# A change to a kernel

A Trainium2 kernel in raw Bass. Each change is traced through the code before it is run; then its result is given, and at the end why.

## The inputs

From the reference program:

~~~python
D_MODEL = 1024
BATCH = 1
SEQ = 256
DEPTH = 2
D_MIX = D_MODEL
D_A = D_MIX // 4
H_A = 4
HD_A = D_A // H_A
CHUNK = 128
D_B = D_MIX // 2
H_B = 4
DH_B = D_B // (2 * H_B)
D_C = D_MIX // 4
G_C = 4
GD_C = D_C // G_C
POOL_WINDOWS = (2, 4, 8, 16)
D_IN = 2 * D_A + 3 * D_B + D_C
Q_BLOCK = 128
NUM_BUCKETS = 32
MAX_EXACT = NUM_BUCKETS // 2
MAX_DISTANCE = 128
D_FF = 2816
N_EXPERTS = 8
TOP_K = 2
D_FF_EXPERT = 3584
N_DENSE = (DEPTH + 1) // 2
N_MOE = DEPTH // 2
ALPHA = (2 * DEPTH) ** 0.25
BETA = (8 * DEPTH) ** -0.25
EPS = 1e-5
F32 = jnp.float32
BRANCH_W = D_MODEL // 2
N_BRANCH = 3
NSA_HEADS = 8
NSA_GROUPS = 2
NSA_HPG = NSA_HEADS // NSA_GROUPS
NSA_DH = BRANCH_W // NSA_HEADS
NSA_KV = NSA_GROUPS * NSA_DH
CMP_BLOCK = 32
CMP_STRIDE = 16
CMP_HIDDEN = 2 * NSA_DH
SEL_BLOCK = 64
SEL_TOPK = 8
WINDOW = 512
RET_HEADS = 4
RET_DV = BRANCH_W // RET_HEADS
RET_DK = RET_DV // 2
RET_CHUNK = 128
ROPE_BASE = 10000.0
CONV_CH = BRANCH_W
CONV_WIDTH = 31
REL_BUCKETS = 32
def setup_inputs(seed=0):
    out = dict(first_inputs(seed))
    for name, value in second_inputs(seed + 1).items():
        if name != "x":
            out[name + "_2"] = value
    return out
def setup_inputs(seed=0):
    import zlib
    import numpy as np
    out = dict(_drawn_inputs(seed))
    spreads = {}
    factors = {'gmlp_bs': 6.241,
     'diff_subln_g': 4.886,
     'cmp_pe_k_2': 3.604,
     'ret_gn_2': 2.932,
     'conv_b_2': 2.988,
     'conv_ln_b_2': 6.472}
    for name, (base, spread) in spreads.items():
        noise = np.random.default_rng([zlib.crc32(name.encode()), seed]).standard_normal(out[name].shape)
        drawn = base * np.exp(spread * noise) if base else spread * noise
        out[name] = jnp.asarray(drawn.astype(out[name].dtype))
    for name, factor in factors.items():
        out[name] = (out[name] * factor).astype(out[name].dtype)
    return out
~~~

## The kernel

This version passes the check below. Parts that the changes do not touch are left out, as marked.

~~~python
import math
import numpy as np
import concourse.bass as bass
from concourse import mybir
from contextlib import ExitStack
F32 = mybir.dt.float32
F32R = mybir.dt.float32r
I32 = mybir.dt.int32
U32 = mybir.dt.uint32
ALU = mybir.AluOpType
ACT = mybir.ActivationFunctionType
AX = mybir.AxisListType
P = 128
SEQ, D = 256, 1024
TB = SEQ // P
KC = D // P
DEPTH = 2
HEADS1, DH1 = 4, 64
D_FF, N_EXP, D_FFE = 2816, 8, 3584
# ... lines 20 to 22 left out
CMP_BLOCK, CMP_STRIDE = 32, 16
N_CMP = SEQ // CMP_STRIDE - CMP_BLOCK // CMP_STRIDE + 1
D_FF2 = 4096
BUCKETS, MAX_DIST = 32, 128
# ... lines 27 to 33 left out
EXPERT_COLS, EXPERT_UNITS, EXPERT_HIGHS = 2048, 9, 4
EXPERT_OWN = 7
# ... lines 36 to 45 stand in the diff
          (3352, 512)] + [(3864 + 512 * i, 512) for i in range(6)]
FF_PARTS = [[(c, min(512, D_FF - c)) for c in range(a, min(a + 1536, D_FF), 512)] for a in (0, 1536)]
FF2_PARTS = [[(c, 512) for c in range(a, a + 2048, 512)] for a in (0, 2048)]
MOE_TILES = D_FFE // 512
# ... lines 50 to 56 left out
    return sum([narrow_units([t for t in part for _ in range(matrices)])
                + wide_units(sum(width for _, width in part)) for part in parts], [])
# ... lines 59 to 84 left out
STREAM1 = IN1 + OUT1 + FF1 + IN1 + OUT1
# ... lines 86 to 92 left out
        self.slot, self.free, self.loads, self.last = [], [], [], [-1] * len(spans)
# ... lines 94 to 112 left out
class Tally:
    def __init__(self):
        self.n = 0
    def take(self, k=1):
        self.n += k
        return self.n - k
class Signals:
    def __init__(self, sem, suffix=""):
# ... lines 121 to 123 left out
        self.unit_done = sem("unit_done" + suffix)
        self.tile_full = sem("tile_full" + suffix)
# ... lines 126 to 134 left out
class Counts:
    def __init__(self):
        self.unit, self.split, self.tile, self.full = Tally(), Tally(), Tally(), Tally()
# ... lines 138 to 144 stand in the diff
GAIN_ROW, GAIN_AFTER = [0, 0, 0, 0, 2, 0, 1, 2, 0], [None, 0, 1, 2, None, 4, 4, 4, 5]
EXPERT_CHUNKS, EXPERT_ROWS = EXPERT_COLS // 512, EXPERT_COLS // D
TILE_UNITS, BACK_UNITS = KC // EXPERT_CHUNKS, D_FFE // P // EXPERT_ROWS
MOE_UNITS = 2 * MOE_TILES * TILE_UNITS + BACK_UNITS
PAIRS, PAIR_UNITS = MOE_TILES // 2, 2 * TILE_UNITS
PAIRED, FIRST_UNITS = 2 * PAIRS * PAIR_UNITS, 2 * MOE_TILES * TILE_UNITS
assert FIRST_UNITS == 2 * BACK_UNITS
LAST_TILE = MOE_TILES - 1
TAIL_AT, SCATTER_AT, GATES_AT = 1, (3, 5), 7
# ... lines 154 to 170 left out
def few(r):
    return r % 2 == 1 or r >= N_EXP
# ... lines 173 to 179 stand in the diff
    at, cols = lot[0:2]
    first = at - cols if at < 2 * FEW else at
    return slice(first, first + P)
def gather_columns(lots_):
# ... lines 184 to 192 stand in the diff
    if s > N_EXP:
        return [(s - 1, m) for m in range(MOE_UNITS)]
    units = []
    for i in range(FIRST_UNITS):
        if s < N_EXP:
            units.append((s, i))
# ... lines 199 to 204 stand in the diff
    if i == FIRST_UNITS - 1:
        return [BACK_UNITS - 1]
# ... lines 207 to 209 left out
def first_place(r, i):
    if r == LARGE:
        m, k = divmod(i % (2 * TILE_UNITS), TILE_UNITS)
        return [i // (2 * TILE_UNITS)], m, k, [m]
    if i < PAIRED:
        pair, at = divmod(i, 2 * PAIR_UNITS)
        m, k = divmod(at, PAIR_UNITS)
# ... lines 217 to 223 stand in the diff
    return gathers(r) and r < N_EXP - 1
def turned_after(r, i):
# ... lines 226 to 229 left out
    return [i // 4 - 2, i // 4 - 1] if i >= 9 and i % 8 == 1 else []
def adds_up(r):
# ... lines 232 to 241 stand in the diff
    return added_after(r, i - 2) + (added_after(r, i - 1) if i == FIRST_UNITS - 1 else [])
def gather_at(r):
    return LARGE_GATHER_AT if r == LARGE else ADDED_GATHER_AT if adds_up(r) else GATHER_AT
# ... lines 245 to 255 stand in the diff
        if s == N_EXP - 1:
            eng.wait_ge(routed, 2)
# ... lines 258 to 271 left out
def build(nc, A, out):
    ctx = ExitStack()
    with ctx:
        def sb(name, shape, dt=F32, where=ctx):
            return where.enter_context(nc.sbuf_tensor(name, shape, dt))
# ... lines 277 to 280 left out
        def sem(name):
            return ctx.enter_context(nc.semaphore(name))
        units_, units_low = shared("units", [P, (UNITS + 1) * 1024])
        high_ = sb("high", [P, HIGHS * 1024], F32R)
        def part(v, i, cols=1024):
# ... lines 286 to 293 left out
        zbuf, zparts = shared("zbuf", [P, 8192])
# ... lines 295 to 299 left out
        gbuf, gparts = shared("gbuf", [P, 5120])
# ... lines 301 to 312 left out
        gain, gain_parts = shared("gain", [P, 3, D])
        bias2, bias2_parts = shared("bias2", [P, NSA_H, SEQ])
        consts = sb("consts_sb", [P, 768 + NSA_H])
        ident, triu, before, iota = (consts[:, i * P:(i + 1) * P] for i in range(4))
# ... lines 317 to 370 left out
        gathered_many = [act_t[i][:, 0:4, :].rearrange("p c (h n) -> p (c h) n", h=2) for i in range(2)]
        gathered_few = [params_parts[:, i * 1024:(i + 1) * 1024].rearrange("p (c n) -> p c n", n=P)
# ... lines 373 to 378 stand in the diff
            at, width = lot[0] - columns.start, columns.stop - columns.start
            return bank[:, 0:2 * width].rearrange("p (i n) -> p i n", i=2)[:, :, at:at + lot[1]]
        def pairs_of(bank):
            return bank[:, :].rearrange("p (k n c) -> p k c n", c=EXPERT_ROWS, n=P)
        def in_order(v):
            return v.rearrange("p (k c n) -> p k c n", c=EXPERT_ROWS, n=P)
        x_parts = [x_high, x_low]
        sel_parts = sc_parts[:, :, :, :].rearrange("p b m n -> p b (m n)")
# ... lines 387 to 389 left out
        gate_many, gate_large, gate_one = (small[:, 60 + i:61 + i] for i in range(3))
# ... lines 391 to 393 left out
        hide_t = [zparts[:, i * 4096:i * 4096 + D_FFE].rearrange("p (c n) -> p c n", n=CAP) for i in range(2)]
        raw_few = [gbuf[:, a:a + 1024].rearrange("p (i n) -> p i n", i=2) for a in (0, 2048)]
# ... lines 396 to 399 left out
        order_of = plain[:, 0:280].rearrange("p (i k e) -> p i k e", k=N_EXP - 1, e=N_EXP)
        order_is = plain[:, 320:376].rearrange("p (k e) -> p k e", e=N_EXP)
# ... lines 402 to 421 stand in the diff
        def silu_of(r, t):
            return hs_e[:, (t + (r == LARGE)) % 2, :]
        caps = scratch[:, 0:16].rearrange("p (m e) -> p m e", m=2)
        over_cap = scratch[:, 16:32].rearrange("p (m e) -> p m e", m=2)
        sums = [scratch[:, a:a + 24] for a in (32, 56)]
# ... lines 427 to 490 left out
        tiles = [ctx.enter_context(nc.psum_tensor(f"tile{i}", [P, 512], F32)) for i in range(4)]
        aux = [ctx.enter_context(nc.psum_tensor(f"aux{i}", [P, 512], F32)) for i in range(4)]
        spare, banks_of_out = aux[2:4], tiles + aux[0:2]
# ... lines 494 to 497 left out
        S = Signals(sem)
# ... lines 499 to 534 left out
        ye_ready = sem("ye_ready")
        order_ready = sem("order_ready")
        spare_full = sem("spare_full")
# ... lines 538 to 543 stand in the diff
        scale_ready = sem("scale_ready")
# ... lines 545 to 561 left out
        def expert_unit(sig_, n):
            return n - len(STREAM1) if sig_ is S else -1
        def slot(sig_, n):
            m = expert_unit(sig_, n)
            if m >= 0:
                k = EXPERTS.slot[m]
                return expert_ring[k], expert_lows[k], expert_loaded[k], EXPERTS.loads[m]
            where, raw, low = (RAW1, ring1, lows1) if sig_ is S else (RAW2, ring, lows)
            k = where.slot[n]
            return raw[k], low[k], sig_.unit_loaded[k], where.loads[n]
# ... lines 572 to 595 left out
                 + [("norm_final_2", None, None)])
# ... lines 597 to 602 stand in the diff
            C = Counts()
            def unit(sig_, dst, src, n=None):
# ... lines 605 to 612 left out
                sp.dma_start(dst(memory), src).then_inc(loaded, 16)
# ... lines 614 to 765 left out
        def _(pe):
            C = Counts()
            SG = [S]
# ... lines 769 to 953 left out
            for l in range(DEPTH):
# ... lines 955 to 1075 left out
                else:
# ... lines 1077 to 1100 left out
                    for to, parts in enumerate([[(before_r, 0)], [(ones_r, 0), (before_r, 1)], [(ones_r, 0), (ones_r, 1)]]):
                        for i, (m, b) in enumerate(parts):
                            mm = nc.tensor.matmul(bank[:, to * 8:to * 8 + 8], m, mask[:, b, :],
# ... lines 1104 to 1117 stand in the diff
                        wait(pe, spare_evac[n % 2], n // 2)
                        return spare[n % 2]
                    def spare_done(*name):
# ... lines 1121 to 1133 stand in the diff
                            rows_, col = stationary(lot), lot[2]
                            for b in range(TB):
                                nc.tensor.transpose(bank[:, b * P:(b + 1) * P], sel[:, b, rows_], ident)
                            for b in range(TB):
                                weights = (gate_of if r == 0 else gates)[:, b, col:col + 1]
                                mm = nc.tensor.matmul(bank[:, SEQ:SEQ + 1], sel[:, b, rows_], weights,
                                                      start=(b == 0), stop=(b == TB - 1))
                            mm.then_inc(spare_full, 1)
# ... lines 1142 to 1156 left out
                    def turn_tile(r, t):
                        if not few(r):
# ... lines 1159 to 1163 left out
                            mm.then_inc(spare_full, 1)
                        if few(r) and not adds_up(r):
                            raws_of(r, t)
                            bank = spare_bank("folded", r, t)
                            for m in range(2):
                                for c in range(4):
                                    at = m * 4 * FEW + c * FEW
                                    mm = nc.tensor.matmul(bank[:, at:at + FEW], raw_of(r, t, m)[:, c * P:(c + 1) * P],
# ... lines 1172 to 1179 stand in the diff
                            bank = spare_bank("raw", r, t, m)
                            for c in range(4):
                                at = slice(c * P, (c + 1) * P)
                                mm = nc.tensor.transpose(bank[:, at], raw_of(r, t, m)[:, at], ident)
                            mm.then_inc(spare_full, 1)
                    held, gated_before, last_spare = {}, C.gated.n, []
                    def take_bank(n, taken_out, value):
                        if n in held:
                            pe.wait_ge(*held[n])
                        held[n] = taken_out, value
# ... lines 1190 to 1196 stand in the diff
                                if few(r):
                                    take_bank(bank, raw_ready, C.raws.take() + 1)
                                elif m == 0:
# ... lines 1200 to 1207 stand in the diff
                        for t, bank in enumerate(banks):
                            for c in range(2 if paired else EXPERT_CHUNKS):
                                if paired:
                                    at_k, row_, at = 2 * k + c, c, slice(t * 512, (t + 1) * 512)
                                else:
                                    at_k, row_ = EXPERT_CHUNKS * k + c, c // 2
                                    at = slice((c % 2) * 512, (c % 2 + 1) * 512)
                                start, stop = at_k == 0, at_k == KC - 1
                                if few(r):
                                    mm = products_few(tiles[bank], both[:, at_k, :], high[:, row_, at], low[:, row_, at],
                                                      start, stop)
# ... lines 1219 to 1254 stand in the diff
                                chunk = EXPERT_ROWS * k + c
                                start, stop = chunk == 0, chunk == D_FFE // P - 1
# ... lines 1257 to 1262 left out
                            if last and h == 0:
                                mm.then_inc(S.tile_full, 1)
                        mm.then_inc(S.unit_done, 1)
                    def first_matrices(r, back, late):
                        arrived = C.aux.n - 4
                        for i in range(FIRST_UNITS):
                            if r == 0 and i < 4:
                                evacuated_to(arrived + i + 1)
# ... lines 1271 to 1278 stand in the diff
                            if i == TAIL_AT and back is not None:
                                turn_tile(back, LAST_TILE)
# ... lines 1281 to 1286 left out
                            for t in turned_after(r, i):
                                turn_tile(r, t)
# ... lines 1289 to 1295 stand in the diff
                            if k == TAIL_AT:
                                turn_tile(r, LAST_TILE)
# ... lines 1298 to 1536 left out
        def _(act):
            C = Counts()
            SG = [S]
# ... lines 1540 to 1632 left out
            STREAM, END = [STREAM1], [len(STREAM1)]
# ... lines 1634 to 1636 left out
            for l in range(DEPTH):
# ... lines 1638 to 1675 left out
                else:
# ... lines 1677 to 1687 left out
                    for b in range(TB):
                        nc.scalar.activation(x_high[:, b, :], x[:, b, :], ACT.Copy).then_inc(x_high_ready, 1)
                    def highs_gathered(lots_):
                        for j in range(4):
                            n = C.aux.take()
                            act.wait_ge(S.aux_full, n + 1)
                            for lot in lots_:
                                nc.scalar.activation(gathered(lot)[0][:, 2 * j:2 * j + 2, :],
                                                     gathered_bank(aux[n % 4], lots_, lot),
                                                     ACT.Copy).then_inc(S.turned_high, 1)
                    def spare_in(*name):
                        n = spare_at[name]
                        act.wait_ge(spare_full, n + 1)
                        return spare[n % 2], spare_evac[n % 2]
# ... lines 1702 to 1708 stand in the diff
                        ins.then_inc(evacuated, 1)
                    def gates_in(r):
                        for lot in lots(r):
                            rows_, g = ((sel_whole, gate_many) if lot[3] else (sel_t, gate_one) if few(r)
                                        else (sel_large, gate_large))
                            bank, evacuated = spare_in("gates", r, lot[2])
                            nc.scalar.activation(rows_, bank[:, 0:SEQ].rearrange("p (b n) -> p b n", b=TB), ACT.Copy)
# ... lines 1716 to 1721 stand in the diff
                        if not few(r):
                            bank, _ = spare_in("turned", r, t)
                            nc.scalar.activation(hidden_many(t)[0], bank[:, :].rearrange("p (c n) -> p c n", n=CAP),
                                                 ACT.Copy).then_inc(S.turned_high, 1)
# ... lines 1726 to 1729 left out
                    def silu_added(r, t):
                        n = spare_at["raw", r, t, 0]
                        act.wait_ge(spare_evac[n % 2], n // 2 + 1)
                        nc.scalar.activation(product_of(r, t)[0], product_of(r, t)[0], ACT.Silu).then_inc(few_silu, 1)
                    def high_few(r, t):
                        if adds_up(r):
                            act.wait_ge(few_added, MOE_TILES * (r - LARGE) + t + 1)
# ... lines 1737 to 1746 stand in the diff
                            if few(r):
# ... lines 1748 to 1768 stand in the diff
                                silu_added(back, LAST_TILE)
# ... lines 1770 to 1773 left out
                            for t in turned_after(r, i):
# ... lines 1775 to 1789 stand in the diff
                        for k in range(BACK_UNITS):
# ... lines 1791 to 1793 left out
                            if k == TAIL_AT + 2:
                                high_few(r, LAST_TILE)
# ... lines 1796 to 1805 stand in the diff
                            else:
                                act.wait_ge(S.unit_done, C.unit.n)
                            at = slice(h * 512, (h + 1) * 512)
                            if few(r):
                                nc.scalar.activation(ye_high[:, at], banks_of_out[out_bank(r, h)][:, :], ACT.Copy,
                                                     scale=gate_one).then_inc(ye_high_ready, 1)
                            else:
                                nc.scalar.activation(ye[:, at], aux[h][:, :], ACT.Copy,
                                                     scale=gate_many).then_inc(ye_ready, 1)
# ... lines 1815 to 1984 left out
        def _(dve):
            C = Counts()
            SG = [S]
            STREAM = [STREAM1]
# ... lines 1989 to 2022 left out
            def summed(b, h):
                if (b, h) == (TB - 1, 1):
                    dve.wait_ge(SG[0].unit_done, C.unit.n)
                    first = sums_at[wides.take()]
                else:
                    dve.wait_ge(SG[0].sum_full, C.sums.take() + 1)
# ... lines 2029 to 2033 left out
            def sums_taken():
                dve.wait_ge(SG[0].sum_evac, C.summed.n)
            def split(limit):
# ... lines 2037 to 2042 stand in the diff
                        weights, low = halves(weights), halves(low)
                    else:
                        weights, low, high = (v[:, 0:STREAM[0][n]] for v in (weights, low, high))
                    V.tensor_tensor(low, weights, high, ALU.subtract).then_inc(SG[0].low_ready, 1)
# ... lines 2047 to 2049 left out
            def ask_rstd(groups, value, scale, eps, first=0):
                asked.take()
                V.tensor_scalar(rs_in[:, first:first + groups], value, scale, eps, ALU.mult, ALU.add).then_inc(var_ready, 1)
                return asked.n
            def rstd(groups, value, scale, eps):
                dve.wait_ge(rstd_ready, ask_rstd(groups, value, scale, eps))
# ... lines 2056 to 2432 left out
            def find_order():
# ... lines 2434 to 2447 left out
                large = column_of(LARGE)
# ... lines 2449 to 2451 left out
            def find_extra():
                rows, flags = 2 * TB + 1, [P, TB, 2, N_EXP]
                for m in range(2):
                    V.memset(caps[:, m, 0:MANY], float(CAP + m * FEW))
# ... lines 2456 to 2462 stand in the diff
                step(V.tensor_tensor(over_cap, over(by_round[:, 2 * TB, 0:N_EXP], 2), caps, ALU.is_gt))
# ... lines 2464 to 2521 left out
            def tile_in(r, t):
                if not few(r):
                    bank, evacuated_ = spare_in("turned", r, t)
                    high, low = hidden_many(t)
                    dve.wait_ge(S.turned_high, C.turned.take() + 1)
                    V.tensor_tensor(low, bank[:, :].rearrange("p (c n) -> p c n", n=CAP), high,
                                    ALU.subtract).then_inc(evacuated_, 1)
                if few(r) and not adds_up(r):
                    bank, evacuated_ = spare_in("folded", r, t)
                    dve.wait_ge(few_silu, C.folded.take() + 1)
                    g = product_of(r, t)[0]
                    V.tensor_tensor(g, g, bank[:, 4 * FEW:8 * FEW].rearrange("p (c n) -> p c n", n=FEW),
                                    ALU.mult).then_inc(evacuated_, 1)
# ... lines 2535 to 2550 stand in the diff
                    dve.wait_ge(ye_high_ready, C.back.take() + 1)
                    at = slice(h * 512, (h + 1) * 512)
                    V.scalar_tensor_tensor(ye_low[:, at], banks_of_out[out_bank(r, h)][:, :], gate_one, ye_high[:, at],
                                           ALU.mult, ALU.subtract).then_inc(ye_ready, 1)
            def gate_hidden(r, t, bank):
                dve.wait_ge(silu_ready, C.silu.take() + 1)
                silu = in_order(silu_of(r, t))
                V.tensor_tensor(silu, silu, pairs_of(tiles[bank]), ALU.mult).then_inc(S.gated, 1)
            def split_x(b):
# ... lines 2560 to 2572 stand in the diff
                            gate_hidden(r, t, bank)
# ... lines 2574 to 2594 left out
                    if r == 0 and i == 11:
# ... lines 2596 to 2601 stand in the diff
                    back_low(back)
# ... lines 2603 to 2959 left out
    large = exact + (np.log(far / np.float32(exact)) / np.float32(math.log(MAX_DIST / exact))
                     * np.float32(BUCKETS - exact)).astype(np.int32)
# ... lines 2962 to 3001 left out
~~~

## The check

Each version is built for the chip and then run in the instruction-level simulator with its race detector on. The run must end, and the outputs must be finite and agree with the reference within bounds. A version can fail by a data race, a semaphore race, a deadlock, NaN or inf, wrong values, a read of memory that it has not written, or a refusal by the build. The simulator fills memory that was never written with NaN and refuses most reads of bytes that still belong to an earlier tile.

## Change 1, to the kernel above

~~~diff
--- before.py
+++ after.py
@@ -36,10 +36,11 @@
 EXPERT_LEAD = EXPERT_HIGHS - 1
 REACH = SEQ + P
 ALIGN = 512
-CAP, FEW = P, P // 2
+CAP, FEW, THIN = P, P // 2, P // 4
 MANY, LARGE = N_EXP // 2, 2
 EXTRA = 2 * SEQ // (P + 1) + 1
 ROUNDS = N_EXP + EXTRA
+THIN_TILES = P // THIN
 assert SEQ <= CAP + 2 * FEW and 2 * SEQ // (MANY + 1) <= 2 * FEW
 TILES1 = [(0, 512), (512, 512), (1024, 512), (1536, 512), (2048, 256)]
 TILES2 = [(0, 512), (512, 512), (1024, 280), (1304, 512), (1816, 512), (2328, 512), (2840, 512),
@@ -138,7 +139,7 @@
         self.aux, self.gated, self.picked, self.own = (Tally() for _ in range(4))
         self.turned, self.silu, self.back = Tally(), Tally(), Tally()
         self.raws, self.folded, self.few_turned = Tally(), Tally(), Tally()
-        self.sums, self.summed, self.spare = Tally(), Tally(), Tally()
+        self.sums, self.summed, self.spare, self.thin = Tally(), Tally(), Tally(), Tally()
 PARAMS1, PARAMS2, CMP2, TABLES2, FILLS = 1 + 9 * DEPTH, 4, 4, 4, 5
 RING_FULL, CMP_LOAD_AT = UNITS - 1, 12
 NORM_STAGE = [1, 2, 4, None, 5, 8, 9, 12, 13]
@@ -173,7 +174,13 @@
 def lots(r):
     if few(r):
         return [(4 * FEW, FEW, column_of(r), False, 1) if r >= N_EXP else (FEW, FEW, column_of(r), False, int(r == LARGE + 3))]
-    return [(2 * FEW, CAP, column_of(r), True, 0)] + ([(4 * FEW, FEW, ROUNDS, False, 1)] if r == LARGE else [])
+    return [(2 * FEW, CAP, column_of(r), True, 0)] + ([(4 * FEW, THIN, ROUNDS, False, 1)] if r == LARGE else [])
+def thin(lot):
+    return lot[1] == THIN
+def gather_order(r):
+    return (0, 2, 4, 6, 1, 3, 5, 7) if any(map(thin, gathered_lots(r))) else tuple(range(8))
+def bank_lots(r, i):
+    return [lot for lot in gathered_lots(r) if i == 0 or not thin(lot)]
 def gathered_lots(r):
     return [lot for q in gathered_by(r) for lot in lots(q)]
 def stationary(lot):
@@ -184,9 +191,9 @@
     first, end = min(lot[0] for lot in lots_), max(lot[0] + lot[1] for lot in lots_)
     return slice(first, max(end, first + P))
 def outputs_before(r):
-    return 2 * r + (2 if r > LARGE else 0)
+    return 2 * r + (1 if r > LARGE else 0)
 def few_before(r):
-    return sum(few(q) or q == LARGE for q in range(r))
+    return sum(few(q) for q in range(r))
 def column_of(r):
     return r if r >= N_EXP else MANY + r // 2 if few(r) else r // 2
 def step_units(s):
@@ -199,6 +206,11 @@
         if s > 0:
             units += [(s - 1, FIRST_UNITS + k) for k in back_after(s, i)]
     return units
+def large_units():
+    stream = [unit for s in range(N_EXP + 1) for unit in step_units(s)]
+    at = [n for n, (r, _) in enumerate(stream) if r == LARGE]
+    assert [stream[n][1] for n in at] == list(range(MOE_UNITS))
+    return at
 def back_after(s, i):
     if s in (LARGE + 1, N_EXP):
         return [i // 2] if i % 2 else []
@@ -217,7 +229,7 @@
         banks = [0, 1] if r == LARGE + 1 else [2 * m, 2 * m + 1]
         return [2 * pair, 2 * pair + 1], m, k, banks
     m, k = divmod(i - PAIRED, TILE_UNITS)
-    return [LAST_TILE], m, k, [m if r == LARGE + 1 else 2 * m]
+    return [LAST_TILE], m, k, [m if r in (LARGE - 1, LARGE + 1) else 2 * m]
 def closes(r, i):
     return first_place(r, i)[2] == (PAIR_UNITS if r != LARGE and i < PAIRED else TILE_UNITS) - 1
 def gathers_within(r):
@@ -232,10 +244,10 @@
     return r in (LARGE, LARGE + 1)
 def added_after(r, i):
     if r == LARGE:
-        return [i // 4 - 1] if i >= 6 and i % 4 == 2 else []
+        return [i // 4] if i % 4 == 2 else []
     return [i // 4 - 2 + i % 8 - 1] if r == LARGE + 1 and i >= 9 and i % 8 in (1, 2) else []
 def lows_after(r, i):
-    if i < 2 or not (few(r) or r == LARGE):
+    if i < 2 or not few(r):
         return []
     if not adds_up(r):
         return turned_after(r, i - 2)
@@ -245,11 +257,11 @@
 def choose_at(r):
     return LARGE_CHOOSE_AT if r == LARGE else ADDED_CHOOSE_AT if adds_up(r) else CHOOSE_AT + (2 if r == 0 else 0)
 def tail_added_at(r):
-    return TAIL_AT + (r == LARGE) if adds_up(r) else None
+    return TAIL_AT if r == LARGE + 1 else None
 def tail_low_at(r):
-    if r is None or not (few(r) or r == LARGE):
+    if r is None or not few(r):
         return None
-    return TAIL_AT + 2 + (r == LARGE)
+    return TAIL_AT + 2
 def rounds(eng, body, routed, extra, ids=False):
     named = []
     for s in range(N_EXP + 1):
@@ -373,6 +385,8 @@
                         for i in range(2)]
         def gathered(lot):
             _, _, _, many, place = lot
+            if thin(lot):
+                return [thin_x]
             return gathered_many if many else [gathered_few[place][:, :, i * FEW:(i + 1) * FEW] for i in range(2)]
         def gathered_bank(bank, lots_, lot):
             columns = gather_columns(lots_)
@@ -402,20 +416,19 @@
         extra_parts = plain[:, 0:320].rearrange("p (i j f) -> p i j f", j=EXTRA, f=2 * N_EXP)
         scratch = gbuf[:, 1024:1280]
         ye, large_ye = gbuf[:, 1024:2048], gain[:, 0, :]
-        large_raw = [[gbuf[:, a:a + 512] for a in (2048, 2560)], [gbuf[:, 0:512], zbuf[:, 3584:4096]]]
-        large_rows = ([gain_parts[:, i, :].rearrange("p (c n) -> p c n", n=P) for i in range(3)]
-                      + [zparts[:, 3584:4096].rearrange("p (c n) -> p c n", n=P)])
-        def large_hidden(chunk, chunks=1):
-            return large_rows[chunk // KC][:, chunk % KC:chunk % KC + chunks, :]
+        thin_x = params[:, KC * P:KC * (P + THIN)].rearrange("p (c n) -> p c n", n=THIN)
+        thin_raw = [gbuf[:, 2560:3072], zbuf[:, 3584:4096]]
+        thin_hidden = gain[:, 2, 0:D_FFE // P * THIN].rearrange("p (c n) -> p c n", n=THIN)
+        thin_products = gain[:, 1, 0:8 * THIN].rearrange("p (i c n) -> p i c n", i=2, n=THIN)
         def raw_of(r, t, m):
-            return large_raw[t == LAST_TILE][m] if r == LARGE else raw_few[m][:, t % 2, :]
+            return thin_raw[m] if r == LARGE else raw_few[m][:, t % 2, :]
         def product_of(r, t):
-            rows_ = ([gain[:, i, :] for i in range(3)] + [zbuf[:, 3584:4096]])[t // 2] if r == LARGE else zbuf[:, 0:D_FFE]
-            first = t % 2 * 4 if r == LARGE else 4 * t
-            both = rows_.rearrange("p (c n) -> p c n", n=P)[:, first:first + 4, :]
+            if r == LARGE:
+                return thin_products[:, 0], thin_products[:, 1]
+            both = zbuf[:, 4 * t * P:4 * (t + 1) * P].rearrange("p (c n) -> p c n", n=P)
             return both[:, :, FEW:P], both[:, :, 0:FEW]
-        def hidden_few(r, t):
-            both = large_hidden(4 * t, 4) if r == LARGE else hide_t[0][:, 4 * t:4 * t + 4, :]
+        def hidden_few(t):
+            both = hide_t[0][:, 4 * t:4 * t + 4, :]
             return [both[:, :, i * FEW:(i + 1) * FEW] for i in range(2)]
         def hidden_many(t):
             return [part[:, 4 * t:4 * t + 4, :] for part in hide_t]
@@ -538,6 +551,9 @@
         spare_evac = [sem(f"spare_evac{i}") for i in range(2)]
         few_added = sem("few_added")
         raw_ready = sem("raw_ready")
+        thin_done = sem("thin_done")
+        thin_raw_ready = sem("thin_raw_ready")
+        large_cleared = sem("large_cleared")
         few_silu = sem("few_silu")
         few_high = sem("few_high")
         few_low = sem("few_low")
@@ -597,6 +613,7 @@
         def row(src, width):
             return src.rearrange("(o n) -> o n", o=1).to_broadcast([P, width])
         turned_at, scored_at, sums_at, spare_at = {}, {}, [], {}
+        large_at = large_units()
         block = ctx.enter_context(nc.Block())
         @block.sync
         def _(sp):
@@ -1104,14 +1121,21 @@
                                                   start=(i == 0), stop=(i == len(parts) - 1))
                     mm.then_inc(S.aux_full, 1)
                     keep_busy(3)
-                    def gather_bank(bank, part, chosen, lots_, j):
+                    def gather_bank(bank, part, chosen, lots_, j, rest=None):
                         columns = gather_columns(lots_)
                         width = columns.stop - columns.start
+                        both = [slice(lot[0], lot[0] + lot[1]) for lot in lots_ if thin(lot)]
                         for i in range(2):
                             at = slice((2 * j + i) * P, (2 * j + i + 1) * P)
                             for b in range(TB):
                                 mm = nc.tensor.matmul(bank[:, i * width:(i + 1) * width], part[:, b, at],
-                                                      chosen[:, b, columns], start=(b == 0), stop=(b == TB - 1))
+                                                      chosen[:, b, columns], start=(b == 0),
+                                                      stop=(b == TB - 1 and not both))
+                            for own in both:
+                                first = i * width + own.start - columns.start
+                                for b in range(TB):
+                                    mm = nc.tensor.matmul(bank[:, first:first + THIN], rest[:, b, at],
+                                                          chosen[:, b, own], start=False, stop=(b == TB - 1))
                         return mm
                     def spare_bank(*name):
                         n = spare_at[name] = C.spare.take()
@@ -1121,13 +1145,13 @@
                         n = spare_at[name]
                         pe.wait_ge(spare_evac[n % 2], n // 2 + 1)
                     def gather(r, k):
-                        if k == 0:
+                        if k == gather_order(r)[0]:
                             pe.wait_ge(S.picked, C.picked.take() + 1)
                             if r == 0:
                                 pe.wait_ge(x_split, TB)
                         j, i = divmod(k, 2)
                         bank = spare_bank("gathered", r, k)
-                        gather_bank(bank, x_parts[i], sel_parts, gathered_lots(r), j).then_inc(spare_full, 1)
+                        gather_bank(bank, x_parts[i], sel_parts, bank_lots(r, i), j, x_parts[1]).then_inc(spare_full, 1)
                     def turn_gates(r):
                         for lot in lots(r):
                             bank = spare_bank("gates", r, lot[2])
@@ -1172,8 +1196,10 @@
                                                           fold[:, :], start=True, stop=True)
                             mm.then_inc(spare_full, 1)
                     def raws_of(r, t):
-                        raws = 2 * (t + 1 if r == LARGE else min(2 * (t // 2 + 1), MOE_TILES))
-                        pe.wait_ge(raw_ready, 2 * MOE_TILES * few_before(r) + raws)
+                        if r == LARGE:
+                            pe.wait_ge(thin_raw_ready, 2 * (t + 1))
+                        else:
+                            pe.wait_ge(raw_ready, 2 * MOE_TILES * few_before(r) + min(2 * (t // 2 + 1), MOE_TILES))
                     def turn_raw(r, t):
                         raws_of(r, t)
                         for m in range(2):
@@ -1190,7 +1216,42 @@
                     def products_few(bank, both, high, low, start, stop):
                         nc.tensor.matmul(bank[:, :], both, high, start=start, stop=False)
                         return nc.tensor.matmul(bank[:, :], both, low, start=False, stop=stop)
+                    def thin_tiles(bank, lhs, weights, start, stop):
+                        for c, (rows_, of) in enumerate(zip(lhs, weights)):
+                            at = slice(c * THIN, (c + 1) * THIN)
+                            mm = nc.tensor.matmul(bank[at, :], rows_, of, start=start, stop=stop,
+                                                  tile_position=(0, c * THIN))
+                        return mm
+                    def thin_unit(i):
+                        weights, _, loaded, loads = slot(S, len(STREAM1) + large_at[i])
+                        pe.wait_ge(loaded, 16 * loads)
+                        if i < FIRST_UNITS:
+                            (t,), m, k, _ = first_place(LARGE, i)
+                            if i == 0:
+                                spare_done("gathered", LARGE - 1, 4)
+                                spare_done("gathered", LARGE - 1, 6)
+                            if k == 0:
+                                take_bank(2 + m, thin_raw_ready, 2 * t + m + 1)
+                            chunks = weights.rearrange("p (c n) -> p c n", c=EXPERT_CHUNKS)
+                            mm = thin_tiles(tiles[2 + m], [thin_x[:, EXPERT_CHUNKS * k + c, :] for c in range(EXPERT_CHUNKS)],
+                                            [chunks[:, c, :] for c in range(EXPERT_CHUNKS)], k == 0, k == TILE_UNITS - 1)
+                        else:
+                            k = i - FIRST_UNITS
+                            if k == 0:
+                                take_bank(2, ye_ready, outputs_before(LARGE) + 1)
+                            if k % 2 == 0:
+                                pe.wait_ge(few_added, k // 2 + 1)
+                            chunks = weights.rearrange("p (c h n) -> p c h n", c=EXPERT_ROWS, h=2)
+                            at = [(c, h) for h in range(2) for c in range(EXPERT_ROWS)]
+                            mm = thin_tiles(tiles[2], [thin_hidden[:, EXPERT_ROWS * k + c, :] for c, _ in at],
+                                            [chunks[:, c, h, :] for c, h in at], k == 0, k == BACK_UNITS - 1)
+                        mm.then_inc(thin_done, 1)
+                    def thin_ahead():
+                        reach = C.unit.n - len(STREAM1) + EXPERT_LEAD
+                        while C.thin.n < MOE_UNITS and large_at[C.thin.n] <= reach:
+                            thin_unit(C.thin.take())
                     def first_unit(r, i):
+                        thin_ahead()
                         tiles_, m, k, banks = first_place(r, i)
                         if k == 0:
                             for bank in banks:
@@ -1200,8 +1261,6 @@
                                     take_bank(bank, silu_ready, C.silu.take() + 1)
                                 else:
                                     take_bank(bank, S.gated, gated_before + C.full.take() + 1)
-                            if r == LARGE:
-                                take_bank(2 + m, raw_ready, C.raws.take() + 1)
                         high, low = unit()
                         both = gathered_few[lots(r)[-1][4]]
                         paired = len(tiles_) > 1
@@ -1219,36 +1278,23 @@
                                 else:
                                     mm = products(tiles[bank][:, :], [part[:, at_k, :] for part in gathered_many],
                                                   high[:, row_, at], low[:, row_, at], start, stop)
-                                if r == LARGE:
-                                    mm = products_few(tiles[2 + m], both[:, at_k, :], high[:, row_, at],
-                                                      low[:, row_, at], start, stop)
                         mm.then_inc(S.unit_done, 1)
                     def hidden_done(r, t):
                         if not few(r):
                             spare_done("turned", r, t)
-                        if few(r) or r == LARGE:
+                        else:
                             pe.wait_ge(few_low, MOE_TILES * few_before(r) + t + 1)
                     def back_unit(r, k):
-                        out_first = outputs_before(r) + (2 if r == LARGE else 0)
+                        thin_ahead()
+                        out_first = outputs_before(r) + (1 if r == LARGE else 0)
                         if k == 0:
                             for h in range(2):
-                                if r == LARGE:
-                                    take_bank(2 + h, ye_ready, outputs_before(r) + h + 1)
                                 take_bank(out_bank(r, h), ye_ready, out_first + h + 1)
                             hidden_done(r, LAST_TILE - 3)
                         if k in (BACK_UNITS - 6, BACK_UNITS - 4, BACK_UNITS - 2):
                             hidden_done(r, k // 2)
                         high, low = unit()
                         last = k == BACK_UNITS - 1
-                        if r == LARGE:
-                            for h in range(2):
-                                at = slice(h * 512, (h + 1) * 512)
-                                for c in range(EXPERT_ROWS):
-                                    chunk = EXPERT_ROWS * k + c
-                                    mm = products_few(tiles[2 + h], large_hidden(chunk)[:, 0, :], high[:, c, at],
-                                                      low[:, c, at], chunk == 0, chunk == D_FFE // P - 1)
-                                if last:
-                                    mm.then_inc(S.tile_full, 1)
                         for h in range(2):
                             at = slice(h * 512, (h + 1) * 512)
                             for c in range(EXPERT_ROWS):
@@ -1271,8 +1317,8 @@
                             if i == 0:
                                 for q in range(r + 1):
                                     if r in gathered_by(q):
-                                        spare_done("gathered", q, 6)
-                                        spare_done("gathered", q, 7)
+                                        for k in gather_order(q)[-2:]:
+                                            spare_done("gathered", q, k)
                             first_unit(r, i)
                             for k in back_after(r, i) if back is not None else []:
                                 back_unit(back, k)
@@ -1289,7 +1335,7 @@
                             for t in added_after(r, i):
                                 turn_raw(r, t)
                             if i in gather_at(r) and gathers_within(r):
-                                gather(r, gather_at(r).index(i))
+                                gather(r, gather_order(r)[gather_at(r).index(i)])
                     def second_matrix(r, late):
                         for k in range(BACK_UNITS):
                             back_unit(r, k)
@@ -1702,7 +1748,7 @@
                     def gathered_in(r, k):
                         j, i = divmod(k, 2)
                         bank, evacuated = spare_in("gathered", r, k)
-                        lots_ = gathered_lots(r)
+                        lots_ = bank_lots(r, i)
                         for lot in lots_:
                             ins = nc.scalar.activation(gathered(lot)[i][:, 2 * j:2 * j + 2, :],
                                                        gathered_bank(bank, lots_, lot), ACT.Copy)
@@ -1716,6 +1762,17 @@
                             nc.scalar.activation(g, bank[:, SEQ:SEQ + 1], ACT.Copy).then_inc(evacuated, 1)
                     def raw_out(r, t, m, bank):
                         nc.scalar.activation(in_order(raw_of(r, t, m)), pairs_of(tiles[bank]), ACT.Copy).then_inc(raw_ready, 1)
+                    def thin_out():
+                        reach = C.unit.n - 1 - len(STREAM1) + EXPERT_LEAD
+                        while C.thin.n < 2 * MOE_TILES and large_at[TILE_UNITS * C.thin.n + TILE_UNITS - 1] <= reach:
+                            n = C.thin.take()
+                            t, m = divmod(n, 2)
+                            act.wait_ge(thin_done, TILE_UNITS * (n + 1))
+                            if t > 0:
+                                turned = spare_at["raw", LARGE, t - 1, m]
+                                act.wait_ge(spare_evac[turned % 2], turned // 2 + 1)
+                            nc.scalar.activation(in_order(thin_raw[m]), pairs_of(tiles[2 + m]),
+                                                 ACT.Copy).then_inc(thin_raw_ready, 1)
                     def silu_out(r, t, bank):
                         nc.scalar.activation(in_order(silu_of(r, t)), pairs_of(tiles[bank]), ACT.Silu).then_inc(silu_ready, 1)
                     def tile_in(r, t):
@@ -1737,10 +1794,10 @@
                         else:
                             n = spare_at["folded", r, t]
                             act.wait_ge(spare_evac[n % 2], n // 2 + 1)
-                        nc.scalar.activation(hidden_few(r, t)[0], product_of(r, t)[0], ACT.Copy).then_inc(few_high, 1)
+                        nc.scalar.activation(hidden_few(t)[0], product_of(r, t)[0], ACT.Copy).then_inc(few_high, 1)
                     def tiles_out(r, i):
                         tiles_, m, _, banks = first_place(r, i)
-                        if m == 1 and not few(r) and r != LARGE:
+                        if m == 1 and not few(r):
                             return
                         act.wait_ge(S.unit_done, closed[-1])
                         for t, bank in zip(tiles_, banks):
@@ -1748,21 +1805,17 @@
                                 raw_out(r, t, m, bank)
                             elif m == 0:
                                 silu_out(r, t, bank)
-                        if r == LARGE and m == 1:
-                            raw_out(r, tiles_[0], 1, 3)
                     closed = []
                     def first_matrices(r, back, late):
-                        folds = few(r) or r == LARGE
                         for i in range(FIRST_UNITS):
                             used(1)
+                            thin_out()
                             closed.append(C.unit.n)
-                            if r == LARGE:
-                                for t in lows_after(r, i):
-                                    high_few(r, t)
                             if closes(r, i) and not (r != LARGE and (turned_after(r, i) or added_after(r, i))):
                                 tiles_out(r, i)
                             if back is not None:
                                 used(len(back_after(r, i)))
+                                thin_out()
                             if i == TAIL_AT and back is not None:
                                 tile_in(back, LAST_TILE)
                             if back is not None and i == tail_added_at(back):
@@ -1775,15 +1828,13 @@
                                 tile_in(r, t)
                             for t in added_after(r, i):
                                 silu_added(r, t)
-                            if r == LARGE and i % 4 == 2:
-                                raw_out(r, i // 4, 0, 2)
                             if closes(r, i) and r != LARGE and (turned_after(r, i) or added_after(r, i)):
                                 tiles_out(r, i)
                             if few(r):
                                 for t in lows_after(r, i):
                                     high_few(r, t)
                             if i in gather_at(r) and gathers_within(r):
-                                gathered_in(r, gather_at(r).index(i))
+                                gathered_in(r, gather_order(r)[gather_at(r).index(i)])
                         if back is not None:
                             back_out(back)
                     def second_matrix(r):
@@ -1796,10 +1847,13 @@
                         back_out(r)
                     def back_out(r):
                         if r == LARGE:
+                            act.wait_ge(thin_done, MOE_UNITS)
+                            act.wait_ge(large_cleared, 1)
                             for h in range(2):
-                                act.wait_ge(S.tile_full, C.full.take() + 1)
-                                nc.scalar.activation(large_ye[:, h * 512:(h + 1) * 512], tiles[2 + h][:, :], ACT.Copy,
-                                                     scale=gate_large).then_inc(ye_ready, 1)
+                                rows_ = slice(h * FEW, (h + 1) * FEW)
+                                ins = nc.scalar.activation(large_ye[rows_, h * 512:(h + 1) * 512], tiles[2][rows_, :],
+                                                           ACT.Copy, scale=gate_large[rows_, :])
+                            ins.then_inc(ye_ready, 1)
                         for h in range(2):
                             if h == 0:
                                 act.wait_ge(S.tile_full, C.full.take() + 1)
@@ -2037,6 +2091,8 @@
                 while C.split.n < limit:
                     n = C.split.take()
                     dve.wait_ge(SG[0].high_ready, n + 1)
+                    if expert_unit(SG[0], n) in large_at:
+                        dve.wait_ge(thin_done, large_at.index(expert_unit(SG[0], n)) + 1)
                     weights, low, _, _ = slot(SG[0], n)
                     high = high_slot(SG[0], n)
                     if expert_unit(SG[0], n) >= 0:
@@ -2456,7 +2512,7 @@
                     V.memset(caps[:, m, MANY:N_EXP], float(FEW + m * FEW))
                 large = column_of(LARGE)
                 step(V.memset(sums[0], 0.0))
-                V.tensor_scalar(caps[:, :, large:large + 1], caps[:, :, large:large + 1], float(FEW), None, ALU.add)
+                V.tensor_scalar(caps[:, :, large:large + 1], caps[:, :, large:large + 1], float(THIN), None, ALU.add)
                 for v in sums[1:]:
                     ins = V.memset(v, 0.0)
                 step(ins)
@@ -2535,16 +2591,17 @@
             def add_halves(r, t):
                 banks = [spare_in("raw", r, t, m) for m in range(2)]
                 for (bank, evacuated_), dst in zip(banks, product_of(r, t)):
-                    V.tensor_reduce(dst, bank[:, :].rearrange("p (c i n) -> p c n i", c=4, i=2), AX.X,
-                                    ALU.add).then_inc(evacuated_, 1)
+                    V.tensor_reduce(dst, bank[:, :].rearrange("p (c i n) -> p c n i", c=4, n=THIN if r == LARGE else FEW),
+                                    AX.X, ALU.add).then_inc(evacuated_, 1)
                 n = spare_at["raw", r, t, 1]
                 dve.wait_ge(spare_evac[n % 2], n // 2 + 1)
                 dve.wait_ge(few_silu, C.folded.take() + 1)
                 silu, linear = product_of(r, t)
-                V.tensor_tensor(silu, silu, linear, ALU.mult).then_inc(few_added, 1)
+                V.tensor_tensor(thin_hidden[:, 4 * t:4 * t + 4, :] if r == LARGE else silu, silu, linear,
+                                ALU.mult).then_inc(few_added, 1)
             def low_few(r, t):
                 dve.wait_ge(few_high, C.few_turned.take() + 1)
-                high, low = hidden_few(r, t)
+                high, low = hidden_few(t)
                 V.tensor_tensor(low, product_of(r, t)[0], high, ALU.subtract).then_inc(few_low, 1)
             def back_low(r):
                 for h in range(2):
@@ -2560,13 +2617,9 @@
                 dve.wait_ge(x_high_ready, b + 1)
                 V.tensor_tensor(x_low[:, b, :], x[:, b, :], x_high[:, b, :], ALU.subtract).then_inc(x_split, 1)
             def first_matrices(r, back, late):
-                folds = few(r) or r == LARGE
                 for i in range(FIRST_UNITS):
                     passed(1)
                     tiles_, m, _, banks = first_place(r, i)
-                    if r == LARGE:
-                        for t in lows_after(r, i):
-                            low_few(r, t)
                     if closes(r, i) and m == 1 and not few(r):
                         dve.wait_ge(S.unit_done, C.unit.n)
                         for t, bank in zip(tiles_, banks):
@@ -2596,6 +2649,8 @@
                         find_order()
                     if r == LARGE and i == 11:
                         find_extra()
+                    if r == LARGE + 1 and i == 0:
+                        V.memset(large_ye, 0.0).then_inc(large_cleared, 1)
                     if i == choose_at(r) and gathers_within(r):
                         choose(gathered_lots(r), rank)
                 if back is not None and few(back):
~~~

### Trace

1. Hunks in order.
- Constants: `THIN = P // 4` = 32, `THIN_TILES` = 4; tally `thin`.
- LARGE's second lot becomes `(256, 32, ROUNDS, False, 1)`; `gather_order`, `bank_lots`, `outputs_before` (+1), `few_before` without LARGE, `large_units`, the LAST_TILE banks of r=1.
- `added_after`, `lows_after`, `tail_added_at`, `tail_low_at`: LARGE leaves the high/low path.
- Views `thin_x` (params 1024:1280), `thin_raw` (gbuf 2560:3072, zbuf 3584:4096), `thin_hidden` (gain row 2), `thin_products` (gain row 1).
- Semaphores `thin_done`, `thin_raw_ready`, `large_cleared`.
- PE: the gather with `rest`, `thin_tiles`, `thin_unit`, `thin_ahead`; LARGE's products on tiles[2:4] removed.
- ACT: `thin_out`, `back_out`. DVE: the `split` wait, the cap `THIN`, `add_halves`, the clear of `large_ye`.

2. Sizes. KC=8. The code's chunk arithmetic with `EXPERT_COLS` 2048 gives EXPERT_CHUNKS 4, EXPERT_ROWS 2, TILE_UNITS 2, FIRST_UNITS 28, BACK_UNITS 14, MOE_UNITS 42. `thin_x` has 8*32=256 columns; `thin_hidden` 28*32=896 ≤ 1024; `thin_products` 256. All fit their rows.

3. Gather. With LARGE's lots alone, columns run 128:288, width 160, and two halves take 320 of 512. Even k reads `x_high` over all lots and then adds `x_low` on 256:288 with `start=False`. Does the second half's `start` harm the first? It clears bits over the bank, but half 0 is complete, and the PSUM page of the Trainium skill says that only bits are cleared. Odd k drops the thin lot on PE and ACT alike through `bank_lots(r, i)`. `gathered(lot)[i]` has one entry and is asked only for i=0. Closed.

4. Does `thin_unit(0)` read `thin_x` late enough? It runs at reach = main + 3. Near the join the stream is (1,26), a back unit of r=0, (1,27), then a back unit of r=0 (after i=27), then (2,0), so it falls at about main (1,26). It waits `spare_done("gathered", LARGE-1, 4)` and 6. Order 0,2,4,6 and one in-order ACT put the earlier evacuations first. The values of `GATHER_AT` are left out; four even gathers must come before i=26.

5. `thin_x` overlaps `gathered_few[1]` (params 1024:2048). Place 1 belongs to r=5 and r>=8 otherwise; r=1 and r=3 use place 0. Thin first units end before r=3 is far along, and the later ACT write follows a PE gather issued after them. Closed.

6. `thin_tiles`: output `bank[32c:32c+32, :]`, position (0, 32c), K=128. This matches the tensor page's rule that the output's start partition is the column tile. Each quadrant has its own `start`, and the zero region is per bank and quadrant, so the four groups do not clear each other. Operands `thin_x`, `thin_hidden` come from plain buffers and the raw weights are unsplit. First matrix: chunk c at columns 512c equals the old `(c//2, c%2)` addressing. Back: quadrant 2h+c.

7. Raw path. Four quadrants hold partial sums over K. After the transpose, bank columns are (c, i=4, n=32), and `"p (c i n) -> p c n i"` with n=THIN reduces all four. Shapes match `thin_products` [P,4,32] and `thin_hidden[:, 4t:4t+4, :]`. Closed.

8. `thin_raw` reuse. `raw_few[1]` slot 1 is gbuf 2560:3072, used by r=1 for t=5, which the PE folds at i=25 (`[i // 4 - 2, i // 4 - 1]` = 4, 5). ACT writes `thin_raw[0]` after `thin_done` 2, from a PE unit later than that fold. zbuf 3584:4096 lies beyond product tile 6 (ends at 3584). For t>0 ACT waits on the evacuation of raw(t-1, m), so the transpose has read. Closed.

9. Banks. `take_bank(2 + m, thin_raw_ready, 2*t + m + 1)`: thin unit 4 waits for 1, unit 6 for 2, unit 26 for 12. The back takes bank 2 with `ye_ready` 5; the held wait is 13. r=1's last tile moves to banks 0 and 1, r=3 uses 0 and 1, so 2 and 3 stay free for LARGE. Closed.

10. Deadlock? DVE split of unit u+3 waits `thin_done`, and PE issues that thin unit at main u before it needs later lows. Thin 4t needs `thin_raw_ready` for tile t-1, which needs the evacuation of tile t-2, done by DVE near i=4(t-2)+2; thin 4t comes at i of 4t-3 or later. ACT's `thin_out` for tile 1 may sit at the top of i=3 waiting on raw(0,0); PE issues that transpose at the end of i=2 needing `thin_raw_ready` 2, already issued, and DVE increments the evacuation before it waits `few_silu`. No cycle. Back: k=12 needs `few_added` 7, met from LARGE's i=26.

11. The low write. DVE may overwrite raw bytes if low aliases them; `dve.wait_ge(thin_done, large_at.index(...) + 1)` holds it until the PE has read. The lookahead of `passed` is left out; EXPERT_LEAD is the matching constant.

12. Counts. `raw_ready`, `few_low` and `few_high` lose LARGE together with `few_before`. `few_silu` and `few_added` keep LARGE's seven. `tile_full` loses two increments and ACT's two takes. `ye_ready` loses one: 3 per LARGE, matching `outputs_before(3)` = 7. Scatter's wait value is left out.

13. Output. Rows 0:64 carry half 0 and rows 64:128 half 1; the rest is cleared by `large_cleared`, which ACT awaits. One increment on the second activation covers the first because ScalarE's queue is strict FIFO. Partition starts 0 and 64 are quadrant starts.

14. Scatter must add four row copies, so sel columns 256:384 need four copies of the 32 one-hot columns. `stationary(lot)` gives 256:384, and `turn_gates` transposes all 128. `choose` is left out and unchanged. A few lot already needs two copies (its output rows hold a high and a low half, all scaled by `gate_one`), and a many lot one. A rule of P // cols copies would give four here; a fixed two would leave quadrants 2 and 3 without their copies. `THIN_TILES` is used nowhere in the diff, which raises this doubt without deciding it.

15. Caps: LARGE holds 160, and extra rounds start at 160 and 224, reaching 288 ≥ 256. Loads such as (256,256) need 2+2=4 = EXTRA; (193,161,129) needs 2+1+1=4. Enough.

16. Weighing. No printed line shows a race, a cycle or an illegal operand. The riskiest new access is the raw weight read by thin units, closed by the `thin_done` wait in `split`. The remaining doubt is wrong values should the unseen `choose` write only two copies. The forecast is a pass, with wrong values next.

Verdict before the run: it passes the check (chance of passing: 64 in 100).

### Result

The version failed with a data race.

~~~text
RaceCondition: Single-core race (core 0)
READ(gbuf) without proper synchronization with prior op WRITE(gbuf) which is Activation instruction #322, but this READ is only synchronized with Activation instructions through #321.
Prior Instruction I-18741 : ACT Activation wait:S[unit_done]>=165 out=[dt.float32@gbuf_set+2048:[[5120, 128], [1, 512]]] in=[dt.float32@tile2_set:[[512, 128], [256, 2], [1, 2], [2, 128]], 0, 1, 0] func=ActivationFunctionType.Copy  update:S[raw_ready]++1
Current Instruction I-6284 :  PE Matmult out=[dt.float32@aux3_set+256:[[512, 128], [1, 64]]] in=[dt.float32@fold_set:[[64, 128], [1, 64]], dt.float32@gbuf_set+2048:[[5120, 128], [1, 128]]] start_tensor_calc=True stop_tensor_calc=True tile_size=(128, 128) tile_position=(0, 0) 
~~~

## Trying a fix

The ACT write with the `raw_ready` update copies `tile2` into gbuf 2048:2560, which is `raw_few[1]` with `t % 2 == 0`. The PE read at 2048 writes column 256 of `aux3`, so it is the m=1, c=0 product of a `folded` tile in `turn_tile`. ACT closes a pair of tiles with four increments: m=0 for both tiles, then m=1 for both. For t=0 the old wait was therefore `2 * min(2, 7)` = 4. The change rewrote `raws_of` and dropped the outer 2 for every few round, leaving 2. That counts only the two m=0 copies; the third copy is the one read. The repair has to supply `2 * min(...)` in `raws_of`, the one place that serves both `turn_tile` and `turn_raw`. The LARGE branch, `2 * (t + 1)`, is right.

~~~diff
--- before.py
+++ after.py
@@ -1200,5 +1200,5 @@
                             pe.wait_ge(thin_raw_ready, 2 * (t + 1))
                         else:
-                            pe.wait_ge(raw_ready, 2 * MOE_TILES * few_before(r) + min(2 * (t // 2 + 1), MOE_TILES))
+                            pe.wait_ge(raw_ready, 2 * MOE_TILES * few_before(r) + 2 * min(2 * (t // 2 + 1), MOE_TILES))
                     def turn_raw(r, t):
                         raws_of(r, t)
~~~

The wait becomes 4, 8, 12 and 14 over a few round, the counts ACT reaches when it closes each pair and the last tile, and the values the passing version used within a round. ACT issues those copies without needing the fold that waits for them, so no cycle arises. What may still show is a second fault that the early race hid, most likely wrong values if the unseen `choose` does not write four copies of the thin columns, or a stale scatter count. Chance of passing: 69 in 100.

The patched version passed the check.

The pass confirms the wait as the fault and the patched counts as enough. It bears out neither doubt of the forecast, four copies in `choose` or the scatter count, both of which rested on left-out lines. The patch cures the fault by restoring the factor for `turn_tile` and `turn_raw`, and gives up no part of the change. No other line had to change for the check to pass. The patched version was not run on a chip.

## Why change 1 failed

The page of the Trainium skill on the architecture states the deciding rule: the engines run in parallel and synchronize only through semaphores, so a wait orders a read behind the increments that it counts, not behind later ones. Before the change, the `2 * (...)` around the whole conditional of `raws_of` made the wait count both raws of each tile. On a chip, the short wait could let the fold read stale or half-written rows; not run.

The trace in hindsight. Step 12 fell short. Its sentence "`raw_ready`, `few_low` and `few_high` lose LARGE together with `few_before`" is true of the base term, but the step never checked the per-tile term beside it. Step 1 did not list the `raws_of` rewrite either. The removed line `raws = 2 * (t + 1 if r == LARGE else min(2 * (t // 2 + 1), MOE_TILES))` against the new `min(...)` gives 14 against 7 at t = 6, while `raw_out` makes 14 increments per few expert. That showed the fault before the run.

Step 8 placed r = 1's fold of t = 5 correctly, but looked only at when thin writes follow it, not at what the fold itself waits for. Step 16's "No printed line shows a race" is thus false. The doubt of step 14 about the gate copies did not come true: the patched version passes with only the wait altered. The bank values in step 9 recount correctly.

To carry over. When one wait expression is split into branches, evaluate old and new values for the first and last tile and compare them with the increments the producer makes per tile. A factor outside a conditional must reach every branch whose producer still makes the same increments.
